# A change to a kernel

A Trainium2 kernel in Tile for eight cores. Each change is traced through the code before it is run; then its result is given, and at the end why.

## The inputs

From the reference program:

~~~python
D_MODEL = 1024
BATCH = 1
SEQ = 128
DEPTH = 2
DEC_BATCH = 1
DEC_SEQ = 1024
PAST_LEN = 128
GRID_W = 64
N_MIXERS = 2
EXPAND = 2
D_INNER = EXPAND * D_MODEL
N_HEADS = 8
HEAD_DIM = D_INNER // (2 * N_HEADS)
V_DIM = 2 * HEAD_DIM
AXIS_DIM = HEAD_DIM // 2
ROPE_BASE = 10000.0
N_FOURIER_GROUPS = 8
FOURIER_GROUP_DIM = D_INNER // N_FOURIER_GROUPS
N_FOURIER_LAYERS = (DEPTH + 1) // 2
N_ATTN_LAYERS = DEPTH // 2
Q_BLOCK = 128
EPS = 1e-6
LAMBDA_STD = 0.1
kernel_name = 'hybrid_fnet_diffattn_dit_step'
_drawn_inputs = setup_float32
def setup_float32(seed: int = 0) -> dict:
    key = jax.random.key(0)
    ks = jax.random.split(key, 19)
    nrm = jax.random.normal
    f32 = jnp.float32
    return {
        'x_prompt': nrm(ks[0], (BATCH, SEQ, D_MODEL), f32),
        'x_sample': nrm(ks[1], (DEC_BATCH, DEC_SEQ, D_MODEL), f32),
        'cache_k': nrm(ks[2], (DEC_BATCH, N_ATTN_LAYERS, PAST_LEN, N_HEADS, 2 * HEAD_DIM), f32),
        'cache_v': nrm(ks[3], (DEC_BATCH, N_ATTN_LAYERS, PAST_LEN, N_HEADS, V_DIM), f32),
        'c': nrm(ks[4], (DEC_BATCH, D_MODEL), f32),
        'c_ctx': nrm(ks[5], (D_MODEL,), f32),
        'norm_g': 1.0 + 0.01 * nrm(ks[6], (DEPTH, D_MODEL), f32),
        'w_ada': 0.5 * D_MODEL ** -0.5 * nrm(ks[7], (DEPTH, D_MODEL, 3 * D_MODEL), f32),
        'b_ada': 0.01 * nrm(ks[8], (DEPTH, 3 * D_MODEL), f32),
        'w_in_fourier': D_MODEL ** -0.5 * nrm(ks[9], (N_FOURIER_LAYERS, D_MODEL, 2 * D_INNER), f32),
        'w_out_fourier': D_INNER ** -0.5 * nrm(ks[10], (N_FOURIER_LAYERS, D_INNER, D_MODEL), f32),
        'w_in_attn': D_MODEL ** -0.5 * nrm(ks[11], (N_ATTN_LAYERS, D_MODEL, 4 * D_INNER), f32),
        'w_out_attn': D_INNER ** -0.5 * nrm(ks[12], (N_ATTN_LAYERS, D_INNER, D_MODEL), f32),
        'lam_q1': LAMBDA_STD * nrm(ks[13], (N_ATTN_LAYERS, HEAD_DIM), f32),
        'lam_k1': LAMBDA_STD * nrm(ks[14], (N_ATTN_LAYERS, HEAD_DIM), f32),
        'lam_q2': LAMBDA_STD * nrm(ks[15], (N_ATTN_LAYERS, HEAD_DIM), f32),
        'lam_k2': LAMBDA_STD * nrm(ks[16], (N_ATTN_LAYERS, HEAD_DIM), f32),
        'subln_g': 1.0 + 0.01 * nrm(ks[17], (N_ATTN_LAYERS, V_DIM), f32),
        'final_norm_g': 1.0 + 0.01 * nrm(ks[18], (D_MODEL,), f32),
    }
def setup_float32(seed=0):
    import zlib
    import numpy as np
    out = dict(_drawn_inputs(seed))
    spreads = {}
    factors = {'cache_k': 7.531,
     'cache_v': 6.55,
     'norm_g': 5.907,
     'b_ada': 4.032,
     'lam_q1': 64.0,
     'lam_k1': 64.0,
     'lam_q2': 7.231,
     'lam_k2': 7.907,
     'subln_g': 63.831,
     'final_norm_g': 32.638}
    for name, (base, spread) in spreads.items():
        noise = np.random.default_rng([zlib.crc32(name.encode()), seed]).standard_normal(out[name].shape)
        drawn = base * np.exp(spread * noise) if base else spread * noise
        out[name] = __import__('jax').numpy.asarray(drawn.astype(out[name].dtype))
    for name, factor in factors.items():
        out[name] = (out[name] * factor).astype(out[name].dtype)
    return out
def setup_inputs():
    return {k: jnp.asarray(v).astype(jnp.bfloat16) for k, v in setup_float32(0).items()}
~~~

## The kernel

This version passes the check below.

~~~python
import math
import numpy as np
import concourse.bass as bass
from concourse import mybir
from concourse.replica_groups import PhysicalAddress, get_dma_mask_from_physical, logical_to_physical_core_id
G = [list(range(8))]
BF = mybir.dt.bfloat16
F16 = mybir.dt.float16
F32 = mybir.dt.float32
AF = mybir.ActivationFunctionType
OP = mybir.AluOpType
AX = mybir.AxisListType
EPS = 1e-6
LAM_INIT = 0.8 - 0.6 * math.exp(-0.3)
def input_shard_spec():
    eight = ("core_a", "core_b", "hbm")
    return {
        "w_ada": (None, None, eight),
        "cache_k": (None, None, None, eight, None),
        "cache_v": (None, None, None, eight, None),
    }
def _tables():
    c = np.arange(256)
    def cs(f, a, b, n):
        return f(2 * np.pi * ((a[:, None] * b[None, :]) % n) / n)
    kc = np.arange(129)
    cc = cs(np.cos, c, kc, 256)
    ss = cs(np.sin, c, kc, 256)
    tp = np.concatenate([cc, ss], 1) / 1024.0
    tm = np.concatenate([cc, -ss], 1) / 1024.0
    t = np.stack([tp, tm], 0).reshape(2, 2, 128, 258).transpose(2, 0, 1, 3)
    m = np.arange(512)
    n = np.arange(512)
    cn = cs(np.cos, m, n, 1024).reshape(4, 128, 512).transpose(1, 0, 2)
    sn = cs(np.sin, m, n, 1024).reshape(4, 128, 512).transpose(1, 0, 2)
    seq = np.stack([cn, sn], 1)
    mp = np.arange(128)
    sc = math.sqrt(1024.0 / 128.0)
    seqp = np.stack([cs(np.cos, mp, mp, 128) * sc, cs(np.sin, mp, mp, 128) * sc], 1)
    alt = ((-1.0) ** np.arange(514))[None, :]
    rows = np.repeat(np.arange(16), 64)
    cols = np.tile(np.arange(64), 16)
    inv = 10000.0 ** (-np.arange(0, 64, 2) / 64.0)
    ar, ac = rows[:, None] * inv, cols[:, None] * inv
    ang = np.concatenate([ar, ar, ac, ac], -1).T
    rope = np.stack([np.cos(ang), np.sin(ang)], 1)
    rot = np.zeros((128, 128))
    for a in (0, 64):
        for j in range(32):
            rot[a + 32 + j, a + j] = -1.0
            rot[a + j, a + 32 + j] = 1.0
    eye = np.eye(128)
    f16 = lambda x: np.ascontiguousarray(x).astype(np.float16)
    return dict(
        t=f16(t.reshape(128, -1)),
        seq=f16(seq.reshape(128, -1)),
        seqp=f16(seqp.reshape(128, -1)),
        alt=f16(alt),
        altc=f16(np.repeat(((-1.0) ** np.arange(128))[:, None], 2, 1)),
        rope=f16(rope.reshape(128, -1)),
        re=f16(np.concatenate([rot, eye], 1)),
    )
def kernel(tc, ins, outs):
    nc = tc.nc
    V, S, PE, PL, SP = nc.vector, nc.scalar, nc.tensor, nc.gpsimd, nc.sync
    T = {k: nc.inline_tensor(v, name="tab_" + k) for k, v in _tables().items()}
    from contextlib import ExitStack
    with ExitStack() as es:
        pool = es.enter_context(tc.sbuf_pool(name="main", bufs=1))
        p0g = tc.sbuf_pool(name="p0", bufs=1)
        p0 = p0g.__enter__()
        cst = p0.tile([128, 2, 8], BF, name="cst")
        wada = [p0.tile([128, 8, 384], BF, name=f"wada{l}") for l in range(2)]
        xs_ = ins["x_sample"][0].rearrange("(n t) c -> t n c", t=128)
        xt = p0.tile([128, 9, 1024], BF, name="xt")
        re = pool.tile([128, 256], F16, name="re")
        rows = p0.tile([74, 128], BF, name="rows")
        SP.dma_start(out=cst[:, 0, :], in_=ins["c_ctx"].rearrange("(p k) -> p k", k=8))
        S.dma_start(out=wada[0][:], in_=ins["w_ada"][0].rearrange("(p k) c -> p k c", k=8))
        SP.dma_start(out=cst[:, 1, :], in_=ins["c"][0].rearrange("(p k) -> p k", k=8))
        SP.dma_start(out=xt[:, 0:2, :], in_=xs_[:, 0:2, :])
        S.dma_start(out=re[:], in_=T["re"][:, :])
        S.dma_start(out=xt[:, 2:4, :], in_=xs_[:, 2:4, :])
        SP.dma_start(out=rows[0:16, :], in_=ins["norm_g"].rearrange("l (k p) -> (l k) p", p=128))
        SP.dma_start(out=rows[16:64, :], in_=ins["b_ada"].rearrange("l (k p) -> (l k) p", p=128))
        SP.dma_start(out=rows[64:72, :], in_=ins["final_norm_g"].rearrange("(k p) -> k p", p=128))
        SP.dma_start(out=rows[72:74, :], in_=ins["subln_g"][0].rearrange("(k p) -> k p", p=128))
        pid = SP.partition_id()
        wf = p0.tile([128, 8, 512], BF, name="wf")
        wfi = ins["w_in_fourier"][0].rearrange("(k p) c -> p k c", p=128)
        SP.dma_start(out=wf[:, :, 0:256], in_=wfi[:, :, bass.ds(pid * 256, 256)])
        warm = pool.tile([128, 1], F32, name="warm")
        V.memset(warm[:], 0.0)
        S.activation(warm[:], warm[:], AF.Exp)
        rot, eye = re[:, 0:128], re[:, 128:256]
        eyeb = pool.tile([128, 128], BF, name="eyeb")
        PL.tensor_copy(eyeb[:], eye)
        ones = pool.tile([128, 128], BF, name="ones")
        V.memset(ones[:], 1.0)
        epsb = pool.tile([128, 1], F32, name="epsb")
        V.memset(epsb[:], EPS)
        mhalf = pool.tile([128, 80], F32, name="mhalf")
        V.memset(mhalf[:], -0.5)
        ps1 = tc.psum_pool(name="ps1", bufs=8)
        psp = ps1.__enter__()
        def bank(dt=F32, shape=(128, 512)):
            return psp.tile(list(shape), dt, name="acc", tag="acc")
        def allgather(dst, src, stream=None, pat="R p f -> S p R f"):
            with tc.collective(replica_groups=G, shared_outs=[dst], sems=1, stream=stream) as cc:
                (r,) = cc.sems
                inc = cc.remote_dma_broadcast_einops(dst, src, remote_sem=r, repeat=pat)
                cc.wait_inc(r, inc, acquire=[dst])
        def alltoall(dst, src, stream=None, pat="R p S f -> S p R f"):
            with tc.collective(replica_groups=G, shared_outs=[dst], sems=1, stream=stream) as cc:
                (r,) = cc.sems
                inc = cc.remote_dma_broadcast_einops(dst, src, remote_sem=r, rearrange=pat)
                cc.wait_inc(r, inc, acquire=[dst])
        def gather(cc, sem, dst, src, emit):
            for arm in tc.SwitchCoreId([mybir.EngineType.Pool, mybir.EngineType.SP], n=128):
                me = arm.logical % 8
                phys = [logical_to_physical_core_id(arm.logical - me + p) for p in range(8)]
                to = PhysicalAddress.from_phys(phys[0])
                masks = [get_dma_mask_from_physical(p, phys[0]) for p in phys[1:]]
                if me:
                    cc.remote_dma(
                        dst[:, me], src, remote_sem=sem, pid=to.pnc, routing_id=to.rid, dma_engine_mask=masks[me - 1]
                    )
                else:
                    cc.wait_entry_barrier(synchronizes=[dst[:, 1:8]])
                    cc.wait_inc(sem, sum(m.bit_count() for m in masks), acquire=[dst[:, 1:8]])
                    emit()
        cth = p0.tile([128, 2, 8], F32, name="cth")
        chi = p0.tile([128, 8, 2], F16, name="chi")
        def ada(l):
            a_ps = bank(F32, (128, 6))
            for j in range(3):
                for k in range(8):
                    PE.matmul(
                        a_ps[:, 2 * j : 2 * j + 2], wada[l][:, k, j * 128 : (j + 1) * 128], chi[:, k, :],
                        start=(k == 0), stop=(k == 7),
                    )
            am = pool.tile([128, 6], F32, name=f"am{l}")
            V.tensor_scalar(am[:], a_ps[:], 0.5, None, OP.mult)
            aa = pool.tile([128, 8, 6], F32, name=f"aa{l}")
            allgather(aa[:], am[:])
            return aa
        def params(l, aa):
            m = pool.tile([128, 24, 2], F32, name=f"m{l}")
            V.tensor_tensor(
                m[:], aa[:].rearrange("p r (j c) -> p (r j) c", c=2),
                gT[:, 16 + 24 * l : 40 + 24 * l].unsqueeze(2).to_broadcast([128, 24, 2]), op=OP.add,
            )
            gn = pool.tile([128, 8, 2], F32, name=f"gn{l}")
            V.scalar_tensor_tensor(
                gn[:], m[:, 8:16, :], 1.0, gT[:, 8 * l : 8 * l + 8].unsqueeze(2).to_broadcast([128, 8, 2]),
                op0=OP.add, op1=OP.mult,
            )
            return m[:, 0:8, :], gn, m[:, 16:24, :]
        ss = pool.tile([128, 9], F32, name="ss")
        ms = pool.tile([128, 9], F32, name="ms")
        rvx = pool.tile([128, 9], F32, name="rvx")
        xnA = pool.tile([128, 5, 1024], F16, name="xnA", tag="gA")
        xnB = pool.tile([128, 4, 1024], F16, name="xnB", tag="gB")
        xn = [xnA[:, 0:2], xnA[:, 2:4], xnB[:, 0:2], xnB[:, 2:4], xnA[:, 4:5]]
        def normalize(g):
            stats(g)
            scale(g)
        def stats(g):
            t0, t1 = 2 * g, min(2 * g + 2, 9)
            for t in range(t0, t1):
                if t % 2 == 0:
                    sq = p0.tile([128, 1024], BF, name="sqa", tag="sqa", bufs=1)
                    S.activation(sq[:], xt[:, t, :], AF.Square, accum_out=ss[:, t : t + 1])
                else:
                    sq = p0.tile([128, 1024], BF, name="sqv", tag="sqv", bufs=1)
                    V.scalar_tensor_tensor(
                        sq[:], xt[:, t, :], 1.0, xt[:, t, :], op0=OP.mult, op1=OP.mult, accum_out=ss[:, t : t + 1]
                    )
            V.tensor_scalar(ms[:, t0:t1], ss[:, t0:t1], 1.0 / 1024, EPS, OP.mult, OP.add)
            PL.tensor_tensor(rvx[:, t0:t1], ms[:, t0:t1], mhalf[:, 0 : t1 - t0], op=OP.pow)
        def scale(g):
            for t in range(2 * g, min(2 * g + 2, 9)):
                V.tensor_scalar(xn[g][:, t - 2 * g, :], xt[:, t, :], rvx[:, t : t + 1], None, OP.mult)
        hAB = pool.tile([128, 2, 8, 512], F16, name="hAB", tag="hAB")
        hA, hB = hAB[:, 0], hAB[:, 1]
        hP = pool.tile([128, 8, 128], F16, name="hP", tag="hP", bufs=1)
        E = mybir.EngineType
        with tc.manual_schedule(engines={E.Activation, E.DVE}):
            S.activation(cth[:], cst[:], AF.Tanh, scale=0.5)
            V.scalar_tensor_tensor(chi[:].rearrange("p k c -> p c k"), cth[:], 1.0, cst[:], op0=OP.add, op1=OP.mult)
            aa0 = ada(0)
            stats(0)
            stats(1)
            scale(0)
            r_ps = bank(BF, (128, 74))
            PE.transpose(r_ps[:], rows[:], eyeb[0:74, 0:74])
            gT = pool.tile([128, 74], F32, name="gT")
            V.tensor_copy(gT[:], r_ps[:])
            par = [params(0, aa0)]
            scale(1)
        def hold(dst, after):
            PL.tensor_copy(dst, after)
        late = aa0[:, 7, 0:2]
        for a in (4, 6):
            hold(xt[:, a, 0:2], late)
            SP.dma_start(out=xt[:, a : a + 2, :], in_=xs_[:, a : a + 2, :])
        hold(wf[:, 0, 256:258], late)
        SP.dma_start(out=wf[:, :, 256:512], in_=wfi[:, :, bass.ds(pid * 256 + 2048, 256)])
        hold(xt[:, 8, 0:2], late)
        SP.dma_start(out=xt[:, 8, :], in_=ins["x_prompt"][0])
        tt = p0.tile([128, 2, 2, 258], F16, name="tt")
        hold(tt[:, 0, 0, 0:2], late)
        SP.dma_start(out=tt[:].rearrange("p a b c -> p (a b c)"), in_=T["t"][:, :])
        seq = p0.tile([128, 2, 4, 512], F16, name="seq")
        hold(seq[:, 0, 0, 0:2], late)
        SP.dma_start(out=seq[:].rearrange("p a b c -> p (a b c)"), in_=T["seq"][:, :])
        seqp = p0.tile([128, 2, 128], F16, name="seqp")
        hold(seqp[:, 0, 0:2], late)
        SP.dma_start(out=seqp[:].rearrange("p a b -> p (a b)"), in_=T["seqp"][:, :])
        alt = p0.tile([1, 514], F16, name="alt")
        hold(alt[:, 0:2], late[0:1])
        SP.dma_start(out=alt[:], in_=T["alt"][:, :])
        altc = p0.tile([128, 2], F16, name="altc")
        hold(altc[:, 0:2], late)
        SP.dma_start(out=altc[:], in_=T["altc"][:, :])
        hold(wada[1][:, 0, 0:2], late)
        SP.dma_start(out=wada[1][:], in_=ins["w_ada"][1].rearrange("(p k) c -> p k c", k=8))
        xa = p0.tile([80, 1024], BF, name="xa")
        xb = p0.tile([64, 1024], BF, name="xb")
        hold(xa[:, 0:2], late[0:80])
        SP.dma_start(out=xa[0:64, :], in_=ins["x_sample"][0][bass.ds(pid * 64, 64), :])
        SP.dma_start(out=xa[64:80, :], in_=ins["x_prompt"][0][bass.ds(pid * 16, 16), :])
        hold(xb[:, 0:2], late[0:64])
        for q in range(4):
            SP.dma_start(out=xb[16 * q : 16 * q + 16, :], in_=ins["x_sample"][0][bass.ds(pid * 16 + 512 + 128 * q, 16), :])
        wof = pool.tile([128, 16, 1024], BF, name="wof", tag="W32")
        for q in range(4):
            hold(wof[:, 4 * q, 0:2], late)
            SP.dma_start(out=wof[:, 4 * q : 4 * q + 4, :], in_=ins["w_out_fourier"][0].rearrange("(k p) c -> p k c", p=128)[:, 4 * q : 4 * q + 4, :])
        wa = pool.tile([128, 8, 4, 256], BF, name="wa", tag="W16")
        wai = ins["w_in_attn"][0].rearrange("(k p) c -> p k c", p=128)
        def load_wa(j, after):
            hold(wa[:, 0, j, 0:2], after)
            SP.dma_start(out=wa[:, :, j], in_=wai[:, :, bass.ds(pid * 256 + 2048 * j, 256)])
        rope = pool.tile([128, 2, 1024], F16, name="rope")
        hold(rope[:, 0, 0:2], late)
        SP.dma_start(out=rope[:].rearrange("p a b -> p (a b)"), in_=T["rope"][:, :])
        ck = pool.tile([128, 256], BF, name="ck")
        hold(ck[:, 0:2], late)
        SP.dma_start(out=ck[:], in_=ins["cache_k"][0, 0, :, 0, :])
        lamv = pool.tile([128, 4, 128], BF, name="lamv")
        hold(lamv[:, 0, 0:2], late)
        for j, nm in enumerate(("lam_q1", "lam_k1", "lam_q2", "lam_k2")):
            SP.dma_start(out=lamv[:, j, :], in_=ins[nm][0].partition_broadcast(128))
        subr = pool.tile([128, 256], BF, name="subr")
        hold(subr[:, 0:2], late)
        SP.dma_start(out=subr[:], in_=ins["subln_g"][0].partition_broadcast(128))
        def mod0(dst, k, src, cond, n):
            sh, gn, _ = par[0]
            if n == 1 or k % 2:
                S.activation(
                    dst[:, k, :], src, AF.Identity, scale=gn[:, k, cond : cond + 1], bias=sh[:, k, cond : cond + 1]
                )
            else:
                V.tensor_scalar(
                    dst[:, k, :], src, gn[:, k, cond : cond + 1], sh[:, k, cond : cond + 1], OP.mult, OP.add
                )
        def modulate0(dst, gs, cond):
            n = sum(2 if g < 4 else 1 for g in gs)
            for k in range(8):
                ps = bank(F16, (128, n, 128))
                for j in range(n):
                    PE.transpose(ps[:, j, :], xn[gs[j // 2]][:, j % 2, k * 128 : (k + 1) * 128], eye)
                mod0(dst, k, ps[:].rearrange("p a b -> p (a b)"), cond, n)
        def warm_pe(n, lhs, rhs, getb):
            ps = getb(F32, (128, 512))
            for _ in range(n):
                PE.matmul(ps[:, 0 : rhs.shape[-1]], lhs, rhs, start=True, stop=True)
        warm_pe(5, eyeb[:], xt[:, 2, 0:512], bank)
        modulate0(hA, (0, 1), 1)
        uT = p0.tile([128, 2, 512], F16, name="uT")
        uR = p0.tile([128, 2, 514], F16, name="uR")
        uP = p0.tile([128, 2, 128], F16, name="uP")
        gS = p0.tile([128, 2, 1024], F16, name="gS")
        gP = p0.tile([128, 2, 128], F16, name="gP")
        V.memset(uR[:, :, 0:1], 0.0)
        def silu2(dst, src, n, p):
            th = p.tile([128, 512], F16, name="th", tag="th", bufs=2)
            S.activation(th[:, :n], src, AF.Tanh, scale=0.5)
            V.scalar_tensor_tensor(dst, th[:, :n], 1.0, src, op0=OP.add, op1=OP.mult)
        def project0(ci, h):
            ps = bank()
            hh = (hA, hB)[h]
            for k in range(8):
                PE.matmul(ps[:], wf[:, k, ci * 128 : (ci + 1) * 128], hh[:, k, :], start=(k == 0), stop=(k == 7))
            if ci >= 2:
                silu2(gS[:, ci - 2, h * 512 : (h + 1) * 512], ps[:], 512, p0)
            elif h == 0:
                S.copy(uT[:, ci, :], ps[:])
            else:
                V.tensor_copy(uR[:, ci, 1:513], ps[:, ::-1])
        def project0p():
            psP = bank(F32, (128, 4, 128))
            for ci in range(4):
                for k in range(8):
                    PE.matmul(psP[:, ci, :], wf[:, k, ci * 128 : (ci + 1) * 128], hP[:, k, :], start=(k == 0), stop=(k == 7))
            V.tensor_copy(uP[:], psP[:, 0:2, :])
            silu2(gP[:].rearrange("p a b -> p (a b)"), psP[:, 2:4, :].rearrange("p a b -> p (a b)"), 256, p0)
        for ci in range(4):
            project0(ci, 0)
        normalize(2)
        normalize(3)
        modulate0(hB, (2, 3), 1)
        project0(0, 1)
        project0(1, 1)
        normalize(4)
        modulate0(hP, (4,), 0)
        project0p()
        x0T = pool.tile([128, 8, 144], F32, name="x0T")
        NT = (80, 64)
        OFF = (0, 80)
        def transpose_x0(h, src):
            n = NT[h]
            p2 = bank(BF, (128, 8, n))
            for k in range(8):
                PE.transpose(p2[:, k, :], src[:, k * 128 : (k + 1) * 128], eyeb[:n, :n])
            S.copy(x0T[:, :, OFF[h] : OFF[h] + n], p2[:])
        A = p0.tile([128, 4, 512], F16, name="A")
        def spread(dst, src, parts):
            sv = src.rearrange("p (a b) -> p a b", a=2)
            dv = dst.rearrange("p (a b) -> p a b", a=4)
            V.tensor_copy(dv[:parts, 0:4:2, :], sv[:parts, :, 0:128])
            S.copy(dv[:parts, 1:4:2, :], sv[:parts, :, 128:0:-1])
        def channel_dft():
            for i in range(4):
                ps = bank(F32, (128, 258))
                for ct in range(2):
                    PE.matmul(ps[:], uT[:, ct, 128 * i : 128 * i + 128], tt[:, 0, ct, :], start=(ct == 0), stop=False)
                for ct in range(2):
                    PE.matmul(ps[:], uR[:, ct, 128 * i : 128 * i + 128], tt[:, 1, ct, :], start=False, stop=(ct == 1))
                spread(A[:, i, :], ps[:], 128)
            ps = bank(F32, (1, 258))
            for ct in range(2):
                PE.matmul(ps[:], uR[:, ct, 512:513], tt[:, 0, ct, :], start=(ct == 0), stop=(ct == 1))
            spread(Am[:], ps[:], 1)
            ps = bank(F32, (128, 258))
            for ct in range(2):
                PE.matmul(ps[:], uP[:, ct, :], tt[:, 0, ct, :], start=(ct == 0), stop=(ct == 1))
            spread(AP_[:], ps[:], 128)
        Am = p0.tile([1, 512], F16, name="Am")
        AP_ = p0.tile([128, 512], F16, name="AP_")
        channel_dft()
        P1, P2, Q1, Q2 = bank(), bank(), bank(), bank()
        for b_, (ps, c0, cs_) in enumerate(((Q1, 256, 1), (P1, 0, 0), (Q2, 384, 1), (P2, 128, 0))):
            for i in range(4):
                PE.matmul(ps[:], A[:, i, c0 : c0 + 128], seq[:, cs_, i, :], start=(i == 0), stop=(cs_ == 1 and i == 3))
            if cs_ == 0:
                PE.matmul(ps[:], Am[:, c0 : c0 + 128], alt[:, 0:512], start=False, stop=True)
        pm = bank(F32, (128, 2))
        for j in range(2):
            for i in range(4):
                PE.matmul(pm[:, j : j + 1], A[:, i, 128 * j : 128 * j + 128], altc[:, 0:1], start=(i == 0), stop=False)
            PE.matmul(pm[:, j : j + 1], Am[:, 128 * j : 128 * j + 128], alt[:, 0:1], start=False, stop=True)
        fP, fQ = bank(F32, (128, 2, 128)), bank(F32, (128, 2, 128))
        for j in range(2):
            PE.matmul(fP[:, j, :], AP_[:, 128 * j : 128 * j + 128], seqp[:, 0, :], start=True, stop=True)
            PE.matmul(fQ[:, j, :], AP_[:, 256 + 128 * j : 384 + 128 * j], seqp[:, 1, :], start=True, stop=True)
        par.append(params(1, ada(1)))
        project0(2, 1)
        project0(3, 1)
        transpose_x0(0, xa)
        transpose_x0(1, xb)
        oA = p0.tile([128, 8, 2, 80], F16, name="oA")
        oB = p0.tile([128, 8, 2, 64], F16, name="oB")
        qs = p0.tile([128, 2, 512], F16, name="qs")
        qP = p0.tile([128, 2, 128], F16, name="qP")
        S.copy(qP[:], fQ[:])
        dP = p0.tile([128, 2, 128], F16, name="dP")
        V.tensor_tensor(dP[:, 0], fP[:, 0], qP[:, 0], op=OP.subtract)
        V.tensor_tensor(dP[:, 1], fP[:, 1], qP[:, 1], op=OP.add)
        for j in range(2):
            V.tensor_tensor(
                oA[:, :, j, 64:80], dP[:, j].rearrange("p (r t) -> p r t", r=8),
                gP[:, j].rearrange("p (r t) -> p r t", r=8), op=OP.mult,
            )
        S.copy(qs[:, 0], Q1[:])
        S.copy(qs[:, 1], Q2[:])
        d = p0.tile([128, 2, 512], F16, name="d")
        e = p0.tile([128, 2, 512], F16, name="e")
        for j, ps in enumerate((P1, P2)):
            V.tensor_tensor(d[:, j], ps[:], qs[:, j], op=(OP.subtract, OP.add)[j])
            V.tensor_tensor(
                oA[:, :, j, 0:64], d[:, j].rearrange("p (r t) -> p r t", r=8),
                gS[:, j, 0:512].rearrange("p (r t) -> p r t", r=8), op=OP.mult,
            )
        rA = p0.tile([128, 8, 160], F16, name="rA")
        alltoall(rA[:], oA[:].rearrange("p s j t -> p s (j t)"), "x")
        for j in (1, 0, 2):
            load_wa(j, rA[:, 7, 0:2])
        for j, ps in enumerate((P1, P2)):
            V.tensor_copy(e[:, j, 0:1], pm[:, j : j + 1])
            V.tensor_tensor(e[:, j, 1:512], ps[:, 511:0:-1], qs[:, j, 511:0:-1], op=(OP.add, OP.subtract)[j])
            V.tensor_tensor(
                oB[:, :, j, :].rearrange("p r (q t) -> p q r t", q=4), e[:, j].rearrange("p (q r t) -> p q r t", q=4, r=8),
                gS[:, j, 512:1024].rearrange("p (q r t) -> p q r t", q=4, r=8), op=OP.mult,
            )
        rB = p0.tile([128, 8, 128], F16, name="rB")
        alltoall(rB[:], oB[:].rearrange("p s j t -> p s (j t)"), "y")
        load_wa(3, rB[:, 7, 0:2])
        x1T = pool.tile([128, 8, 144], F32, name="x1T")
        x1g = [pool.tile([128, 8, 80], F32, name="x1gA"), pool.tile([128, 8, 64], F32, name="x1gB")]
        h1m = [pool.tile([128, 8, 80], F16, name="h1A"), pool.tile([128, 8, 64], F16, name="h1B")]
        h1g = [pool.tile([128, 2, 8, 4, 80], F16, name="hgA", tag="gA"), pool.tile([128, 8, 8, 64], F16, name="hgB", tag="gB")]
        sh1, gn1, gt1 = par[1]
        shb = pool.tile([128, 8, 80], F16, name="shb")
        PL.tensor_copy(shb[:, :, 0:64], sh1[:, :, 1:2].to_broadcast([128, 8, 64]))
        PL.tensor_copy(shb[:, :, 64:80], sh1[:, :, 0:1].to_broadcast([128, 8, 16]))
        SEG = {0: (0, 80, ((0, 64, 1), (64, 80, 0))), 1: (80, 64, ((0, 64, 1),)), 2: (80, 48, ((0, 48, 1),)), 3: (128, 16, ((0, 16, 1),))}
        def outproj(ch, ct, w, src, gate, xin, xout, sq, getbank):
            off, n, parts = SEG[ch]
            r = src[:].rearrange("p r (j t) -> p (r j) t", j=2)
            ps = getbank(F32, (128, n))
            for k in range(16):
                PE.matmul(ps[:], w[:, k, ct * 128 : (ct + 1) * 128], r[:, k, :], start=(k == 0), stop=(k == 15))
            for a, b, cond in parts:
                V.scalar_tensor_tensor(
                    xout[:, ct, off + a : off + b], ps[:, a:b], gate[:, ct, cond : cond + 1],
                    xin[:, ct, off + a : off + b], op0=OP.mult, op1=OP.add,
                )
            if sq is not None:
                S.activation(sq[:, ct, 0:n], xout[:, ct, off : off + n], AF.Square)
        def rstd(ch, sq, getbank, p):
            n = SEG[ch][1]
            st = getbank(F32, (80, 1))
            for k in range(8):
                PE.matmul(st[:n], sq[:, k, 0:n], ones[:, 0:1], start=(k == 0), stop=(k == 7))
            ms = p.tile([80, 1], F32, name="oms1", tag="oms1", bufs=2)
            S.activation(ms[:n], st[:n], AF.Sqrt, bias=epsb[:n], scale=1.0 / 1024)
            rv = p.tile([80, 1], F32, name="orv1", tag="orv1", bufs=2)
            V.reciprocal(rv[:n], ms[:n])
            return rv
        wsq = pool.tile([128, 1], F32, name="wsq")
        V.tensor_scalar(wsq[:], gS[:, 1, 1023:1024], 0.0, 1.0, OP.mult, OP.add)
        S.activation(wsq[:], wsq[:], AF.Sqrt)
        sqx = [pool.tile([128, 8, 80], BF, name=f"sqx{h}") for h in range(2)]
        def out0(h, cts):
            for ct in cts:
                outproj(h, ct, wof, (rA, rB)[h], par[0][2], x0T, x1T, sqx[h], bank)
        def scale0(h, cts):
            for ct in cts:
                for a, b, cond in SEG[h][2]:
                    S.activation(
                        x1g[h][:, ct, a:b], x1T[:, ct, OFF[h] + a : OFF[h] + b], AF.Copy, scale=gn1[:, ct, cond : cond + 1]
                    )
        def stat0(h):
            n = NT[h]
            bc = bank(F32, (128, n))
            for k in range(8):
                PE.matmul(bc[:], ones[:], sqx[h][:, k, 0:n], start=(k == 0), stop=(k == 7))
            rs = pool.tile([128, 80], F32, name="rs", tag="rs", bufs=2)
            S.activation(rs[:, :n], bc[:], AF.Sqrt, bias=epsb[:], scale=1.0 / 1024)
            rb = pool.tile([128, 80], F32, name="rb", tag="rb", bufs=2)
            V.reciprocal(rb[:, :n], rs[:, :n])
            return rb
        def norm0(h, rb):
            n = NT[h]
            for q in range(2):
                sl = slice(4 * q, 4 * q + 4)
                V.tensor_tensor(
                    h1m[h][:, sl], x1g[h][:, sl], rb[:, :n].unsqueeze(1).to_broadcast([128, 4, n]), op=OP.mult
                )
                V.tensor_tensor(h1m[h][:, sl], h1m[h][:, sl], shb[:, sl, 0:n], op=OP.add)
                if h == 0:
                    allgather(
                        h1g[0][:, q].rearrange("p r k t -> p r (k t)"), h1m[0][:, sl].rearrange("p k t -> p (k t)"),
                        ("x", None)[q],
                    )
            if h == 1:
                allgather(h1g[1][:].rearrange("p r k t -> p r (k t)"), h1m[1][:].rearrange("p k t -> p (k t)"), "y")
        E = mybir.EngineType
        with tc.manual_schedule(engines={E.PE, E.Activation, E.DVE}):
            for ct in range(8):
                out0(0, range(ct, ct + 1))
                if ct >= 1:
                    scale0(0, range(ct - 1, ct))
            out0(1, range(0, 1))
            rb = stat0(0)
            scale0(0, range(7, 8))
            norm0(0, rb)
            for ct in range(1, 8):
                out0(1, range(ct, ct + 1))
                scale0(1, range(ct - 1, ct))
            scale0(1, range(7, 8))
            rb = stat0(1)
            S.activation(wsq[:], rb[:, 0:1], AF.Exp, scale=0.0)
            norm0(1, rb)
        p0g.__exit__(None, None, None)
        p1 = es.enter_context(tc.sbuf_pool(name="p1", bufs=1, reuse_waits="tile"))
        getbank = [bank]
        def bank2(dt=F32, shape=(128, 512)):
            return getbank[0](dt, shape)
        vt = p1.tile([128, 9, 256], BF, name="vt")
        SP.dma_start(out=vt[:, 8, :], in_=ins["cache_v"][0, 0, :, 0, :])
        woa = pool.tile([128, 16, 1024], BF, name="woa", tag="W32")
        hAB = pool.tile([128, 2, 8, 512], F16, name="hAB1", tag="hAB")
        hA, hB = hAB[:, 0], hAB[:, 1]
        hP = pool.tile([128, 8, 128], F16, name="hP", tag="hP", bufs=1)
        def copyA(q, eng):
            for k in range(4 * q, 4 * q + 4):
                (S.copy if eng is S else eng.tensor_copy)(hA[:, k, :].rearrange("p (r t) -> p r t", r=8), tokA(k))
                (S.copy if eng is S else eng.tensor_copy)(hP[:, k, :].rearrange("p (r t) -> p r t", r=8), tokP(k))
        def copyB(k, eng):
            (S.copy if eng is S else eng.tensor_copy)(hB[:, k, :].rearrange("p (q r t) -> p q r t", q=4, r=8), tokB(k))
        def tokA(k):
            return h1g[0][:, k // 4, :, k % 4, 0:64]
        def tokP(k):
            return h1g[0][:, k // 4, :, k % 4, 64:80]
        def tokB(k):
            return h1g[1][:, :, k, :].rearrange("p r (q t) -> p q r t", t=16)
        kT = p1.tile([128, 2, 1152], F16, name="kT")
        qT = p1.tile([128, 2, 1024], F16, name="qT")
        kP = p1.tile([128, 2, 128], F16, name="kP")
        qPr = p1.tile([128, 2, 128], F16, name="qPr")
        vP = p1.tile([128, 256], BF, name="vP")
        sg = p1.tile([128, 9, 256], BF, name="sg")
        kvo = p1.tile([128, 512], BF, name="kvo")
        SC = 128.0 ** -0.5
        subs = p1.tile([128, 256], F32, name="subs")
        PL.tensor_scalar(subs[:], subr[:], 0.5 * (1.0 - LAM_INIT), None, OP.mult)
        ckh = p1.tile([128, 256], F16, name="ckh")
        V.tensor_copy(ckh[:], ck[:])
        ckp = bank2(F16, (128, 2, 128))
        for c in range(2):
            PE.transpose(ckp[:, c, :], ckh[:, c * 128 : (c + 1) * 128], eye)
        V.tensor_copy(kT[:, :, 1024:1152], ckp[:])
        pending = []
        def flush():
            while pending:
                pending.pop(0)()
        def project_qk(h, which, c, ps=None, ks=range(8)):
            src = (tokA, tokB)[h]
            dst = (qT, kT)[which]
            if ps is None:
                ps = bank2()
            for k in ks:
                PE.matmul(ps[:], wa[:, k, which, c * 128 : (c + 1) * 128], src(k), start=(k == 0), stop=(k == 7))
            if 7 not in ks:
                return ps
            raw = p1.tile([128, 512], F16, name="raw", tag="raw", bufs=3)
            S.activation(raw[:], ps[:], AF.Copy, scale=(SC if which == 0 else 1.0))
            sl = slice(h * 512, h * 512 + 512)
            xc = p1.tile([128, 512], F16, name="xc", tag="xc", bufs=3)
            xs = p1.tile([128, 512], F16, name="xs", tag="xs", bufs=3)
            V.tensor_tensor(xs[:], raw[:], rope[:, 1, sl], op=OP.mult)
            V.tensor_tensor(xc[:], raw[:], rope[:, 0, sl], op=OP.mult)
            flush()
            def finish():
                p2 = bank2()
                PE.matmul(p2[:], rot, xs[:], start=True, stop=True)
                V.tensor_tensor(dst[:, c, sl], p2[:], xc[:], op=OP.add)
            pending.append(finish)
        def project_vg(i, lhs):
            ps = bank2()
            for k in range(8):
                if k == 6:
                    flush()
                PE.matmul(ps[:], lhs(k), wa[:, k, 2:4, :].rearrange("p a b -> p (a b)"), start=(k == 0), stop=(k == 7))
            th = p1.tile([128, 256], F16, name="tg", tag="tg", bufs=2)
            S.activation(th[:], ps[:, 256:512], AF.Tanh, scale=0.5)
            if i == 8:
                V.tensor_copy(vP[:], ps[:, 0:256])
                V.tensor_copy(kvo[:, 256:512], ps[:, 0:256])
            else:
                V.tensor_copy(vt[:, i, :], ps[:, 0:256])
            s2 = p1.tile([128, 256], F16, name="s2", tag="s2", bufs=2)
            V.scalar_tensor_tensor(s2[:], th[:], 1.0, ps[:, 256:512], op0=OP.add, op1=OP.mult)
            PL.tensor_tensor(sg[:, i, :], s2[:], subs[:], op=OP.mult)
        lp = p1.tile([128, 2, 128], F32, name="lp")
        V.tensor_tensor(lp[:, 0], lamv[:, 0], lamv[:, 1], op=OP.mult)
        V.tensor_tensor(lp[:, 1], lamv[:, 2], lamv[:, 3], op=OP.mult)
        ls = pool.tile([128, 2], F32, name="ls")
        V.tensor_reduce(ls[:], lp[:], AX.X, OP.add)
        le = pool.tile([128, 2], F32, name="le")
        zb = p1.tile([128, 1], F32, name="zb")
        V.tensor_scalar(zb[:], wsq[:], 0.0, None, OP.mult)
        S.activation(le[:], ls[:], AF.Exp, bias=zb[:])
        nlam = pool.tile([128, 1], F32, name="nlam")
        V.tensor_tensor(nlam[:], le[:, 1:2], le[:, 0:1], op=OP.subtract)
        V.tensor_scalar(nlam[:], nlam[:], -LAM_INIT, None, OP.add)
        aoA = p1.tile([128, 8, 2, 80], BF, name="aoA")
        aoB = p1.tile([128, 8, 2, 48], BF, name="aoB")
        ao7 = p1.tile([128, 2, 128], BF, name="ao7")
        st_ = {}
        def region(i, c):
            if i == 8:
                return st_["ps8"][:, c, :]
            return sbig[c][:, 0:1152]
        def scores(i, c):
            if not 0 <= i <= 8:
                return
            if i == 8:
                if c == 0:
                    st_["ps8"] = bank2(F32, (128, 2, 128))
                PE.matmul(region(i, c), qPr[:, c, :], kP[:, c, :], start=True, stop=True)
            else:
                jobs = ((0, 512, 0), (512, 512, 512), (1024, 128, 1024))
                for a, n, ka in jobs:
                    PE.matmul(
                        region(i, c)[:, a : a + n], qT[:, c, i * 128 : (i + 1) * 128], kT[:, c, ka : ka + n],
                        start=True, stop=True,
                    )
            nm = p1.tile([128, 1], F32, name="nm", tag="nm", bufs=4)
            V.tensor_reduce(nm[:], region(i, c), AX.X, OP.max, negate=True)
            st_[("nm", i, c)] = nm
        def expo(i, c):
            if not 0 <= i <= 8:
                return
            w = 128 if i == 8 else 1152
            p = p1.tile([128, 1152], BF, name="p", tag="p", bufs=4)
            z = p1.tile([128, 1], F32, name="z", tag="z", bufs=6)
            S.activation(p[:, 0:w], region(i, c), AF.Exp, bias=st_.pop(("nm", i, c))[:], accum_out=z[:])
            st_[("p", i, c)] = (p, z)
        def diag(i, c):
            if not 0 <= i <= 8:
                return
            p, z = st_[("p", i, c)]
            r = p1.tile([128, 1], F32, name="r", tag="r", bufs=6)
            V.reciprocal(r[:], z[:])
            dg = p1.tile([128, 128], BF, name="dg", tag="dg", bufs=5)
            PL.tensor_scalar(dg[:], eyeb[:], r[:], 1.0 if c == 0 else nlam[:], OP.mult, OP.mult)
            st_[("d", i, c)] = (p, dg)
        def combine(i, part):
            if not 0 <= i <= 8:
                return
            nt = 1 if i == 8 else 9
            (p0_, d0), (p1_, d1) = st_[("d", i, 0)], st_[("d", i, 1)]
            if part == 0:
                st_[("a", i)] = p1.tile([128, 9, 128], BF, name="aT", tag="aT", bufs=2)
            aT = st_[("a", i)]
            a, b = 4 * part, min(4 * part + 4, nt)
            ps = bank2(F32, (128, 4, 128))
            for t in range(a, b):
                PE.matmul(ps[:, t - a, :], p0_[:, t * 128 : (t + 1) * 128], d0[:], start=True, stop=False)
                PE.matmul(ps[:, t - a, :], p1_[:, t * 128 : (t + 1) * 128], d1[:], start=False, stop=True)
            S.copy(aT[:, a:b, :], ps[:, 0 : b - a, :])
        def value(i, a=0, b=9):
            if not 0 <= i <= 8:
                return
            nt = 1 if i == 8 else 9
            aT = st_[("a", i)]
            if a == 0:
                st_[("o", i)] = bank2(F32, (128, 256))[:]
            o = st_[("o", i)]
            for t in range(a, min(b, nt)):
                PE.matmul(o, aT[:, t, :], vP[:] if i == 8 else vt[:, t, :], start=(t == 0), stop=(t == nt - 1))
        def head_out(i):
            if not 0 <= i <= 8:
                return
            o = st_.pop(("o", i))
            sq = p1.tile([128, 256], BF, name="osq", tag="osq", bufs=2)
            ss = p1.tile([128, 1], F32, name="oss", tag="oss", bufs=4)
            S.activation(sq[:], o, AF.Square, accum_out=ss[:])
            og = p1.tile([128, 256], BF, name="og", tag="og", bufs=3)
            V.tensor_tensor(og[:], o, sg[:, i, :], op=OP.mult)
            ms = p1.tile([128, 1], F32, name="oms", tag="oms", bufs=4)
            rv = p1.tile([128, 1], F32, name="orv", tag="orv", bufs=4)
            dr = p1.tile([128, 128], BF, name="dr", tag="dr", bufs=3)
            if i >= 6 and i != 8:
                S.activation(ms[:], ss[:], AF.Sqrt, bias=epsb[:], scale=1.0 / 256)
                V.reciprocal(rv[:], ms[:])
                V.tensor_scalar(dr[:], eyeb[:], rv[:], None, OP.mult)
            else:
                V.tensor_scalar(ms[:], ss[:], 1.0 / 256, EPS, OP.mult, OP.add)
                PL.tensor_tensor(rv[:], ms[:], mhalf[:, 0:1], op=OP.pow)
                PL.tensor_scalar(dr[:], eyeb[:], rv[:], None, OP.mult)
            st_[("g", i)] = og, dr
        def store(i):
            if not 0 <= i <= 8:
                return
            og, dr = st_.pop(("g", i))
            tp = bank2(F32, (128, 2, 128))
            for j in range(2):
                PE.matmul(tp[:, j, :], og[:, j * 128 : (j + 1) * 128], dr[:], start=True, stop=True)
            if i == 8:
                V.tensor_copy(aoA[:, :, :, 64:80], tp[:].rearrange("p j (r t) -> p r j t", r=8))
            elif i < 4:
                V.tensor_copy(aoA[:, 2 * i : 2 * i + 2, :, 0:64], tp[:].rearrange("p j (r t) -> p r j t", r=2))
            elif i == 7:
                V.tensor_copy(ao7[:], tp[:])
            else:
                q = i - 4
                V.tensor_copy(aoB[:, :, :, 16 * q : 16 * q + 16], tp[:].rearrange("p j (r t) -> p r j t", r=8))
        copyA(0, PL)
        early = [project_qk(0, w, c, None, range(4)) for w in (1, 0) for c in range(2)]
        for which in (1, 0):
            for c in range(2):
                project_qk(0, which, c, early.pop(0), range(4, 8))
        copyA(1, V)
        psP = bank2(F32, (128, 4, 128))
        for which in range(2):
            for c in range(2):
                for k in range(8):
                    PE.matmul(
                        psP[:, 2 * which + c, :], wa[:, k, which, c * 128 : (c + 1) * 128], tokP(k), start=(k == 0), stop=(k == 7),
                    )
        flush()
        S.activation(qPr[:], psP[:, 0:2, :], AF.Copy, scale=SC)
        V.tensor_copy(kP[:], psP[:, 2:4, :])
        for k in range(8):
            copyB(k, PL)
        project_vg(8, lambda k: hP[:, k, :])
        kpn = bank2(F16, (128, 256))
        for c in range(2):
            PE.transpose(kpn[:, c * 128 : (c + 1) * 128], kP[:, c, :], eye)
        V.tensor_copy(kvo[:, 0:256], kpn[:])
        for i in range(2):
            project_vg(i, lambda k, i=i: hA[:, k, i * 128 : (i + 1) * 128])
        for c in range(2):
            scores(8, c)
            expo(8, c)
            diag(8, c)
        for i in range(2, 4):
            project_vg(i, lambda k, i=i: hA[:, k, i * 128 : (i + 1) * 128])
        combine(8, 0)
        value(8)
        head_out(8)
        for c in range(2):
            project_qk(1, 1, c)
        project_vg(4, lambda k: hB[:, k, 0:128])
        store(8)
        flush()
        kvg = pool.tile([128, 8, 512], BF, name="kvg", tag="gA")
        allgather(kvg[:], kvo[:])
        SP.dma_start(out=outs[2][0, 0], in_=kvg[:, :, 0:256])
        SP.dma_start(out=outs[3][0, 0], in_=kvg[:, :, 256:512])
        for q in range(4):
            hold(woa[:, 4 * q, 0:2], kvg[:, 7, 510:512])
            SP.dma_start(out=woa[:, 4 * q : 4 * q + 4, :], in_=ins["w_out_attn"][0].rearrange("(k p) c -> p k c", p=128)[:, 4 * q : 4 * q + 4, :])
        woh = p1.tile([128, 2, 1024], BF, name="woh")
        hold(woh[:, 0, 0:2], kvg[:, 7, 510:512])
        SP.dma_start(
            out=woh[:], in_=ins["w_out_attn"][0].rearrange("(k p) c -> p k c", p=128)[:, bass.ds(pid * 2, 2), :]
        )
        ps1.__exit__(None, None, None)
        ps2g = tc.psum_pool(name="ps2", bufs=1, reuse_waits="tile")
        ps2 = ps2g.__enter__()
        getbank[0] = lambda dt, shape: ps2.tile(list(shape), dt, name="b2", tag="b2", bufs=2)
        sbig = [ps2.tile([128, 1536], F32, name=f"s{c}") for c in range(2)]
        scores(0, 0)
        scores(0, 1)
        expo(0, 0)
        diag(0, 0)
        expo(0, 1)
        scores(1, 0)
        for i in range(1, 3):
            project_vg(4 + i, lambda k, i=i: hB[:, k, i * 128 : (i + 1) * 128])
        for c in range(2):
            project_qk(1, 0, c)
        project_vg(7, lambda k: hB[:, k, 384:512])
        ar = [p1.tile([128, 8, 2 * SEG[c][1]], BF, name=f"ar{c}") for c in (0, 2)]
        ao = [aoA, aoB]
        pout = p1.tile([128, 8, 8, 16], F16, name="pout")
        rec = p1.tile([128, 8, 128], F16, name="rec")
        x2T = p1.tile([128, 8, 144], F32, name="x2T")
        sq2 = [p1.tile([128, 8, NT[h]], BF, name=f"sq2{h}") for h in range(2)]
        xf = [p1.tile([128, 8, NT[h]], BF, name=f"xf{h}") for h in range(2)]
        yg = [pool.tile([NT[h], 8, 1024], BF, name=f"yg{h}", tag=("W16", "hAB")[h]) for h in range(2)]
        def exchange(z):
            alltoall(ar[z][:], ao[z][:].rearrange("p s j t -> p s (j t)"), "xy"[z])
        def project_out(cts, gb=None):
            for ct in cts:
                outproj(0, ct, woa, ar[0], gt1, x1T, x2T, None, gb or bank2)
        def square_out(cts):
            for ct in cts:
                S.activation(sq2[0][:, ct, :], x2T[:, ct, 0:80], AF.Square)
                S.activation(xf[0][:, ct, :], x2T[:, ct, 0:80], AF.Copy, scale=gT[:, 64 + ct : 65 + ct])
        def project_partial():
            for q in range(2):
                ps = bank2(F32, (128, 4, 128))
                for c in range(4):
                    ct = 4 * q + c
                    for j in range(2):
                        PE.matmul(
                            ps[:, c, :], woh[:, j, ct * 128 : (ct + 1) * 128], ao7[:, j, :], start=(j == 0), stop=(j == 1)
                        )
                o, i = pout[:, :, 4 * q : 4 * q + 4, :], ps[:].rearrange("p c (s t) -> p s c t", s=8)
                if q == 0:
                    V.tensor_copy(o, i)
                else:
                    S.copy(o, i)
            alltoall(rec[:], pout[:].rearrange("p s c t -> p s (c t)"), "x")
        def sum_partial():
            ps = bank2(F32, (128, 8, 16))
            for r in range(8):
                PE.matmul(ps[:].rearrange("p c t -> p (c t)"), eye, rec[:, r, :], start=(r == 0), stop=(r == 7))
            evict(ps, slice(0, 8), 48, 16)
        def evict(ps, cs_, t0, n):
            nc_ = cs_.stop - cs_.start
            tm = p1.tile([128, nc_, n], F32, name="tm", tag=f"tm{n}", bufs=2)
            V.tensor_tensor(tm[:], ps[:], gt1[:, cs_, 1:2].to_broadcast([128, nc_, n]), op=OP.mult)
            sl = slice(80 + t0, 80 + t0 + n)
            V.tensor_tensor(x2T[:, cs_, sl], tm[:], x1T[:, cs_, sl], op=OP.add)
            S.activation(sq2[1][:, cs_, t0 : t0 + n], x2T[:, cs_, sl], AF.Square)
            V.tensor_tensor(
                xf[1][:, cs_, t0 : t0 + n], x2T[:, cs_, sl],
                gT[:, 64 + cs_.start : 64 + cs_.stop].unsqueeze(2).to_broadcast([128, nc_, n]), op=OP.mult,
            )
        def project_out_small(q):
            r = ar[1][:].rearrange("p r (j t) -> p (r j) t", j=2)
            ps = bank2(F32, (128, 2, 48))
            for c in range(2):
                ct = 2 * q + c
                for k in range(16):
                    PE.matmul(ps[:, c, :], woa[:, k, ct * 128 : (ct + 1) * 128], r[:, k, :], start=(k == 0), stop=(k == 15))
            return ps
        def evict_small(q, ps):
            sl = slice(80, 128)
            for c in range(2):
                ct = 2 * q + c
                V.scalar_tensor_tensor(
                    x2T[:, ct, sl], ps[:, c, :], gt1[:, ct, 1:2], x1T[:, ct, sl], op0=OP.mult, op1=OP.add
                )
            S.activation(sq2[1][:, 2 * q : 2 * q + 2, 0:48], x2T[:, 2 * q : 2 * q + 2, sl], AF.Square)
            for ct in (2 * q, 2 * q + 1):
                S.activation(xf[1][:, ct, 0:48], x2T[:, ct, sl], AF.Copy, scale=gT[:, 64 + ct : 65 + ct])
        def final_transpose(h, ks):
            n = NT[h]
            if ks[0] == 0:
                st_[("tp", h)] = [bank2(BF, (80, n, 128)) for n in (5, 3)]
            for k in ks:
                PE.transpose(st_[("tp", h)][k // 5][:n, k % 5, :], xf[h][:, k, :], eyeb[:])
        def final(h, cc, rv):
            n = NT[h]
            tp = st_.pop(("tp", h))
            y = p1.tile([n, 1024], BF, name=f"y{h}")
            V.tensor_scalar(y[:, 0:640], tp[0][:n].rearrange("p a b -> p (a b)"), rv[:n], None, OP.mult)
            S.activation(y[:, 640:1024], tp[1][:n].rearrange("p a b -> p (a b)"), AF.Copy, scale=rv[:n])
            def emit():
                for src, rs in ((y[:].unsqueeze(1), slice(0, 1)), (yg[h][:, 1:8], slice(1, 8))):
                    if h == 0:
                        SP.dma_start(
                            out=outs[1][0][0:512].rearrange("(r t) c -> t r c", t=64)[:, rs], in_=src[0:64]
                        )
                        SP.dma_start(out=outs[0][0].rearrange("(r t) c -> t r c", t=16)[:, rs], in_=src[64:80])
                    else:
                        for q in range(4):
                            SP.dma_start(
                                out=outs[1][0][512 + 128 * q : 640 + 128 * q].rearrange("(r t) c -> t r c", t=16)[:, rs],
                                in_=src[16 * q : 16 * q + 16],
                            )
            gather(cc, cc.sems[h], yg[h][:], y[:], emit)
        def warm_sqrt():
            w = p1.tile([128, 1], F32, name="wsq2")
            V.tensor_scalar(w[:], st_[("p", 7, 1)][1][:], 0.0, 1.0, OP.mult, OP.add)
            S.activation(w[:], w[:], AF.Sqrt)
        E = mybir.EngineType
        with tc.manual_schedule(engines={E.PE, E.Activation, E.DVE, E.Pool}):
            for i in range(7):
                diag(i, 1)
                store(i - 2)
                head_out(i - 1)
                scores(i + 1, 1)
                expo(i + 1, 0)
                diag(i + 1, 0)
                if i == 5:
                    exchange(0)
                combine(i, 0)
                combine(i, 1)
                if i < 6:
                    scores(i + 2, 0)
                    combine(i, 2)
                    expo(i + 1, 1)
                else:
                    expo(7, 1)
                    project_out((0,), lambda dt, shape: sbig[0][:, 0:80])
                    combine(i, 2)
                    diag(7, 1)
                    warm_sqrt()
                    project_out((1,), lambda dt, shape: sbig[0][:, 512:592])
                value(i)
            store(5)
            head_out(6)
            ps2g.__exit__(None, None, None)
            ps3 = es.enter_context(tc.psum_pool(name="ps3", bufs=1, reuse_waits="tile"))
            for q in range(8):
                ps3.tile([128, 512], F32, name=f"c{q}", tag=f"c{q}")
            ring = [0, 2, 3, 4, 5, 6, 7, 1]
            def bank3(dt, shape):
                ring.append(ring.pop(0))
                return ps3.tile(list(shape), dt, name=f"c{ring[-1]}", tag=f"c{ring[-1]}")
            getbank[0] = bank3
            for part in range(3):
                combine(7, part)
            project_out((2,))
            store(6)
            exchange(1)
            project_out((3,))
            square_out(range(0, 2))
            value(7)
            head_out(7)
            square_out(range(2, 4))
            project_out((4, 5))
            store(7)
            square_out((4, 5))
            project_out((6, 7))
            square_out((6, 7))
            final_transpose(0, range(0, 6))
            project_partial()
            with tc.collective(replica_groups=G, shared_outs=[yg[0][:], yg[1][:]], sems=2) as cc:
                final_transpose(0, range(6, 8))
                final(0, cc, rstd(0, sq2[0], bank2, p1))
                evict_small(0, project_out_small(0))
                evict_small(1, project_out_small(1))
                sum_partial()
                evict_small(2, project_out_small(2))
                evict_small(3, project_out_small(3))
                final_transpose(1, range(0, 6))
                rv = rstd(1, sq2[1], bank2, p1)
                final_transpose(1, range(6, 8))
                final(1, cc, rv)
~~~

## The check

Each version is built for the chip and then run in the instruction-level simulator with its race detector on. The run must end, and the outputs must be finite and agree with the reference within bounds. A version can fail by a data race, a semaphore race, a deadlock, NaN or inf, wrong values, a read of memory that it has not written, or a refusal by the build. The simulator fills memory that was never written with NaN and refuses most reads of bytes that still belong to an earlier tile. Tile gives a tile its slot at its first write; tiles of one tag take their slots in the order in which the code first writes them, while other ready work may be reordered; a deadlock over slots is found when the kernel is built.

## Change 1, to the kernel above

~~~diff
--- before.py
+++ after.py
@@ -843,11 +843,12 @@
                         )
                         SP.dma_start(out=outs[0][0].rearrange("(r t) c -> t r c", t=16)[:, rs], in_=src[64:80])
                     else:
-                        for q in range(4):
-                            SP.dma_start(
-                                out=outs[1][0][512 + 128 * q : 640 + 128 * q].rearrange("(r t) c -> t r c", t=16)[:, rs],
-                                in_=src[16 * q : 16 * q + 16],
-                            )
+                        o = outs[1][0][512:1024].rearrange("(q r t) c -> q t r c", q=4, t=16)[:, :, rs]
+                        if rs.start == 0:
+                            SP.dma_start(out=o, in_=src.rearrange("(q t) r c -> q t r c", q=4))
+                        else:
+                            for q in range(4):
+                                SP.dma_start(out=o[q], in_=src[16 * q : 16 * q + 16])
             gather(cc, cc.sems[h], yg[h][:], y[:], emit)
         def warm_sqrt():
             w = p1.tile([128, 1], F32, name="wsq2")
~~~

### Trace

1. One hunk, inside `emit()` of `final(h, cc, rv)`, in the `h != 0` branch.
 - Before: for each of the two `(src, rs)` pairs, four DMAs each take 16 partitions of `src`.
 - After: a DRAM view `o` with dims (q, t, r, c) is made.
 - For `rs = slice(0, 1)`, one DMA sends all of `y`, viewed as `"(q t) r c -> q t r c"`.
 - For `rs = slice(1, 8)`, the loop over q remains, with `o[q]`.
 - No semaphore, pool tag, PSUM bank or tile shape changes.

2. The DRAM side in numbers. `outs[1][0][512:1024]` is [512, 1024]. `"(q r t) c -> q t r c"` with q=4, t=16 gives r = 512/64 = 8, so row = 512 + 128q + 16r + t. The old view began at 512 + 128q and used `(r t)` with t=16, giving the same row.
 - q=0, r=0, t=0: row 512 in both.
 - q=2, r=3, t=5: row 821 in both.
 - q=3, r=7, t=15: row 1023 in both.
 The destination index is unchanged.

3. The kept loop, for `rs.start == 1`: `o[q]` is [16, 7, 1024], and `src[16*q : 16*q+16]` of `yg[1][:, 1:8]` is [16, 7, 1024]. The partitions are 0..15, 16..31, 32..47 and 48..63, each with dim 0 stepping one partition. This is the earlier transfer under another spelling.

4. Are `rs.start` and the two branches paired properly? The tuple lists `slice(0, 1)` with `y[:].unsqueeze(1)` and `slice(1, 8)` with `yg[h][:, 1:8]`, so the test picks `y` for the single DMA. The name `o` is local to `emit`, and no outer `o` is read after it here.

5. Are `y` and `yg[1]` complete when read? `y` is written by `V.tensor_scalar(y[:, 0:640], ...)` and `S.activation(y[:, 640:1024], ...)` ahead of `gather`. `yg[h]` is acquired by `cc.wait_inc(sem, ..., acquire=[dst[:, 1:8]])` before `emit()`. Neither is moved. Tile tracks the DMA's read of `y` against both writers. The output rows for r=0 and r=1..7 are disjoint, so the single DMA overlaps no sibling's writes.

6. The SBUF operand of the new DMA. `y` for h=1 is [64, 1024] BF, since `NT = (80, 64)`. After `unsqueeze(1)` it is [64, 1, 1024]. The rearrange yields [4, 16, 1, 1024].
 - Dim 0 (q): step 16 partitions, count 4.
 - Dim 1 (t): step one whole partition, count 16.
 - Last dim: 1024 contiguous elements, 2048 bytes.
 Is a later dim that steps partitions legal on the SBUF side of a DMA? The Trainium skill's page "DMA: Bandwidth & Descriptors" says the generator takes the partition from dim 0 only and applies later steps inside that partition's row. It advises doing such blocking with separate DMAs or on the DRAM side. The exemption it names is a destination walked through a shape register; this is a static source.

7. What that reading gives by hand. For q=0, t=0, partition 0 at y's offset is right. For q=0, t=1, the wanted place is partition 1; the one reached is partition 0, 2048 bytes on, past y's row. For q=2, t=8, it is partition 32, 16384 bytes on. For q=3, t=15, it is partition 48, 30720 bytes on. Only 4 of 64 rows would be right; 60 would come from whatever follows `y`.

8. Could the two dims collapse? Steps 16·row and row with count 16 merge into a single dim of 64 partitions, and then the source is plain. The destination cannot merge likewise: q steps 128 rows while 16 values of t span 16 rows. A transfer described with matching shapes on both sides needs q and t split again on the SBUF side. Whether the builder merges the source alone, or the simulator addresses it flat, is not printed. This is the one route to a pass.

9. Size and count: 64 runs of 2048 bytes are far below the descriptor limit. The DMA casts nothing, and the sync queue is legal for a plain copy.

10. Weighing. Destination rows, readiness, semaphores and the remaining loop all hold. The one fault is the SBUF source whose second dim walks partitions. A check of operands would meet it first, at the build, as a form the hardware cannot address. Without such a check, the source runs past `y` into foreign bytes, which would be a bad read, or wrong values in rows of `outs[1]`. The forecast is a refusal by the build, with the out-of-row read as the next most likely outcome, and a pass only if the partition dims are folded together.

Verdict before the run: the build refuses it (chance of passing: 27 in 100).

### Result

The version read memory that it had not written, or went out of bounds.

~~~text
concourse.bass_interp.WorkerFailure: Worker process crashed during simulation: 1 (exit code 1)
Worker 1 raised ValueError: y1_2818: access pattern [[16384, 4], [1, 16384]] at element offset 0, with 2-byte elements, spans bytes [0, 32768) of each partition, counted from the tensor's first byte there, but the tensor's bytes there are [0, 2048). On trn2 a run past the end does not wrap into the next partition: it lands on whatever is allocated after the tensor in the same one. Keep the access inside the tensor, or allocate one tensor that covers the whole range
~~~

## Why change 1 failed

Another version passed the same check. Against the failing version:

~~~diff
--- before.py
+++ after.py
@@ -832,24 +832,23 @@
         def final(h, cc, rv):
             n = NT[h]
             tp = st_.pop(("tp", h))
-            y = p1.tile([n, 1024], BF, name=f"y{h}")
+            y = p1.tile([n, 1024], BF, name="y0")[:] if h == 0 else yg[1][:, 0]
             V.tensor_scalar(y[:, 0:640], tp[0][:n].rearrange("p a b -> p (a b)"), rv[:n], None, OP.mult)
             S.activation(y[:, 640:1024], tp[1][:n].rearrange("p a b -> p (a b)"), AF.Copy, scale=rv[:n])
             def emit():
-                for src, rs in ((y[:].unsqueeze(1), slice(0, 1)), (yg[h][:, 1:8], slice(1, 8))):
-                    if h == 0:
+                if h == 0:
+                    for src, rs in ((y.unsqueeze(1), slice(0, 1)), (yg[0][:, 1:8], slice(1, 8))):
                         SP.dma_start(
                             out=outs[1][0][0:512].rearrange("(r t) c -> t r c", t=64)[:, rs], in_=src[0:64]
                         )
                         SP.dma_start(out=outs[0][0].rearrange("(r t) c -> t r c", t=16)[:, rs], in_=src[64:80])
-                    else:
-                        o = outs[1][0][512:1024].rearrange("(q r t) c -> q t r c", q=4, t=16)[:, :, rs]
-                        if rs.start == 0:
-                            SP.dma_start(out=o, in_=src.rearrange("(q t) r c -> q t r c", q=4))
-                        else:
-                            for q in range(4):
-                                SP.dma_start(out=o[q], in_=src[16 * q : 16 * q + 16])
-            gather(cc, cc.sems[h], yg[h][:], y[:], emit)
+                else:
+                    for q in range(4):
+                        SP.dma_start(
+                            out=outs[1][0][512 + 128 * q : 640 + 128 * q].rearrange("(r t) c -> t r c", t=16),
+                            in_=yg[1][16 * q : 16 * q + 16],
+                        )
+            gather(cc, cc.sems[h], yg[h][:], y, emit)
         def warm_sqrt():
             w = p1.tile([128, 1], F32, name="wsq2")
             V.tensor_scalar(w[:], st_[("p", 7, 1)][1][:], 0.0, 1.0, OP.mult, OP.add)
~~~

The failing line is `SP.dma_start(out=o, in_=src.rearrange("(q t) r c -> q t r c", q=4))`, reached when `rs.start == 0` for h=1. `y` is [64, 1024] BF, so one partition row is 1024 elements, or 2048 bytes. The view makes q dim 0, with step 16·1024 = 16384 elements and count 4. It leaves t (step 1024, count 16) as a later dim, which merges with c (step 1, count 1024) into `[1, 16384]`. That is the reported `[[16384, 4], [1, 16384]]`: 16384 · 2 = 32768 bytes per partition, where the tensor has 2048.

The message says that a run past the tensor's end stays in the same partition. The Trainium skill's DMA page gives the rule behind it: dim 0 alone picks the partition, and later steps run on inside that partition's row.

A chip would be harmed. The page says such a DMA builds and runs, and reads whatever is allocated after the tensor. Only t=0 of each q is right, so 60 of 64 rows in the r=0 slice would be foreign data.

In the repair, `y` for h=1 becomes `yg[1][:, 0]`, and four DMAs read `yg[1][16 * q : 16 * q + 16]`, where dim 0 walks 16 partitions one by one. This cures the fault. The earlier passing kernel was protected by the same slicing, `src[16 * q : 16 * q + 16]`.

The trace in hindsight. Steps 6 and 7 found the cause, and their arithmetic holds: 30720 + 2048 is the 32768 of the message. Step 10 is the false one. It says "A check of operands would meet it first, at the build, as a form the hardware cannot address", and no line or rule was cited for such a check. The skill row that step 6 relied on says that this form builds and runs but mis-addresses, and that only the plain transposed form is rejected. The neighbouring row says the same of a run past the tensor's end. With the 2048-byte row and the overrun already computed, those sentences pointed to an out-of-bounds read.

Step 8 asked only whether q and t merge. The merge that occurred is t with c, since 16 steps of 1024 elements continue the 1024-element row. Step 9's 64 runs of 2048 bytes fit neither side as merged: the source view is four runs of 32768 bytes, and in the destination the 16 rows of each q are adjacent in DRAM as well. Its conclusion about the descriptor limit is unaffected. The remaining steps stand, and no second fault was named.

To carry over. When several SBUF-side DMAs are folded into one by a rearrange, write out the source's step and count per dim and compare the extent that the dims after the first reach together with the partition's row length. If those dims merge into one run that exceeds that length, as t and c did here, expect an out-of-range access.
